# A change to a kernel

A Trainium2 kernel in raw Bass. Each change is traced through the code before it is run; then its result is given, and at the end why.

## The inputs

From the reference program:

~~~python
D_MODEL = 1024
BATCH = 1
SEQ = 256
DEPTH = 2
N_META = 16
BLOCK = 128
PAD = BLOCK - N_META
ROPE_THETA = 10000.0
NORM_EPS = 1e-6
MASK_VALUE = -1e30
MLA_HEADS = 8
MLA_Q_LORA = 256
MLA_KV_LORA = 128
MLA_NOPE = 64
MLA_ROPE = 32
MLA_V = 64
MLA_QK = MLA_NOPE + MLA_ROPE
SB_HEADS = 8
SB_HEAD_DIM = 64
DIFF_HEADS = 4
DIFF_HEAD_DIM = 64
DIFF_V_DIM = 2 * DIFF_HEAD_DIM
N_BRANCHES = 3
MLA_OUT = MLA_HEADS * MLA_V
SB_OUT = SB_HEADS * SB_HEAD_DIM
DIFF_QK = DIFF_HEADS * 2 * DIFF_HEAD_DIM
DIFF_OUT = DIFF_HEADS * DIFF_V_DIM
BRANCH_WIDTH = MLA_OUT + SB_OUT + DIFF_OUT
D_FF = 4 * D_MODEL
IN_SIZES = (MLA_Q_LORA, MLA_KV_LORA, MLA_ROPE,
            SB_OUT, SB_OUT, SB_OUT,
            DIFF_QK, DIFF_QK, DIFF_OUT,
            N_BRANCHES * D_MODEL)
IN_COLS = sum(IN_SIZES)
MOBA_HEAD_DIM = 128
MOBA_HEADS = D_MODEL // (2 * MOBA_HEAD_DIM)
MOBA_BLOCK = 256
MOBA_TOPK = 3
MOBA_QBLOCK = 32
GLA_DV = 128
GLA_HEADS = D_MODEL // (2 * GLA_DV)
GLA_DK = GLA_DV // 2
def setup_inputs(seed=0):
    out = dict(first_inputs(seed))
    for name, value in second_inputs(seed + 1).items():
        if name != "x":
            out[name + "_2"] = value
    return out
def setup_inputs(seed=0):
    import zlib
    import numpy as np
    out = dict(_drawn_inputs(seed))
    spreads = {}
    factors = {'mla_cq_norm_g': 8.0,
     'mla_ckv_norm_g': 6.136,
     'mla_q_norm_g': 8.0,
     'mla_k_norm_g': 7.693,
     'diff_q_norm_g': 3.447,
     'diff_k_norm_g': 3.57,
     'diff_out_norm_g': 3.11,
     'gate_b': 6.011,
     'rpe_bias_2': 10.772,
     'ev_gk_b_2': 8.0,
     'ev_norm_2': 27.923,
     'od_a_log_2': 3.989,
     'od_norm_2': 34.313}
    for name, (base, spread) in spreads.items():
        noise = np.random.default_rng([zlib.crc32(name.encode()), seed]).standard_normal(out[name].shape)
        drawn = base * np.exp(spread * noise) if base else spread * noise
        out[name] = __import__('jax').numpy.asarray(drawn.astype(out[name].dtype))
    for name, factor in factors.items():
        out[name] = (out[name] * factor).astype(out[name].dtype)
    return out
~~~

## The kernel

This version passes the check below. Parts that the changes do not touch are left out, as marked.

~~~python
import math
from contextlib import contextmanager
import numpy as np
import concourse.bass as bass
from concourse import mybir
F32 = mybir.dt.float32
ALU = mybir.AluOpType
ACT = mybir.ActivationFunctionType
AX = mybir.AxisListType.X
P = 128
D = 1024
DC = D // P
SEQ = 256
META = 16
T = META + SEQ
DEPTH = 2
# ... lines 17 to 19 left out
TILES = [(0, META), (META, P), (META + P, P)]
# ... lines 21 to 29 left out
CH = 64
# ... lines 31 to 33 left out
FOUR, HALVES, MOST = (0, 1, 2, 3), (0, 0, 1, 1), (0, 0, 0, 1)
# ... lines 35 to 51 left out
    for t, (t0, n) in enumerate(TILES):
# ... lines 53 to 74 left out
def shape_constants():
# ... lines 76 to 117 left out
    first = 2 * len(HALVES[::2])
# ... lines 119 to 129 left out
    at, out = 0, {}
# ... lines 131 to 151 left out
def dense_parts():
    def wide(name, index, c0, n, rows=D, step=256, r0=0):
        return [(name, index, r0, rows, c0 + s * step, step) for s in range(n)]
    parts = []
    for L in range(DEPTH):
# ... lines 157 to 177 left out
DENSE = dense_parts()
# ... lines 179 to 184 left out
class Done:
    def __init__(self, nc, name, known):
        self.sem, self.n, self.known = nc.alloc_semaphore(name), 0, known.get(name, {})
        self.at, self.turns, self.loop = {}, {}, None
    def up(self, instruction, *what):
        instruction.then_inc(self.sem, 1)
        self.n += 1
        if what:
            self.at[what] = self.n
        return self.n
    def mark(self, *what):
        self.at[what] = self.n
    def of(self, *what):
        return self.known.get(what, 1)
# ... lines 199 to 205 left out
class Ring:
# ... lines 207 to 210 left out
    def landed(self, n):
        return self.ready[n % self.depth], 16 * (n // self.depth + 1)
def advance(steps, n):
    for _ in range(n):
        next(steps, None)
def run(steps):
    for _ in steps:
        pass
def take_turns(parts):
    while parts:
        parts = [p for p in parts if next(p, "end") != "end"]
def build(nc, io, out_ap, known):
    te, ve, ac, po, sp = nc.tensor, nc.vector, nc.scalar, nc.gpsimd, nc.sync
    sb = nc.alloc_sbuf_tensor
    PS = nc.alloc_psum_tensor("PS", [P, 8, 512], F32)
# ... lines 226 to 231 left out
    X, H = sb("X", [P, DC, T], F32), sb("H", [P, DC, T], F32)
# ... lines 233 to 235 left out
    ST = sb("ST", [P, 512], F32)
    EPSC = sb("EPSC", [P, 4], F32)
    ARENA_N = 19608
    AR = sb("AR", [P, ARENA_N], F32)
    WD, WM = sb("wdense", [P, 4, WSLOT], F32), sb("wmoe", [P, 6, WSLOT], F32)
# ... lines 241 to 243 left out
    dense = Ring(WD, 4, [nc.alloc_semaphore(f"dense_landed{s}") for s in range(4)])
    experts_landed = [[nc.alloc_semaphore(f"experts_landed{r}_{L}") for r in range(RING)] for L in range(DEPTH)]
# ... lines 246 to 253 left out
    POS = Done(nc, "po_done", known)
    dense_at = known.get("dense_at", {})
    bank_of = {}
    def flat(a, n, *dims):
        ap = a[:, 0:n]
        if len(dims) == 1:
            return ap.rearrange("p (a b) -> p a b", a=dims[0])
        if len(dims) == 2:
            return ap.rearrange("p (a b c) -> p a b c", a=dims[0], b=dims[1])
        return ap
    def area(at, *dims):
        n = int(np.prod(dims))
        assert at + n <= ARENA_N, (at, n)
        return flat(AR[:, at:at + n], n, *dims[:-1])
    def cst(name, parts=P):
        a, w = CONST_AT[name]
        return CST[0:parts, a:a + w]
# ... lines 271 to 279 left out
    def ps(*what):
        return PS[:, bank_of.get(what, 0), :]
    ident, ones = cst("ident"), cst("ones")
    ONE = EPSC[:, 2:3]
    S = SEQ
    X2, H2 = X[:, :, META:T], H[:, :, 0:S]
# ... lines 286 to 288 left out
    BR = area(0, 12, T)
    A0 = 12 * T
    SQX, LTMP = area(32 * T, DC, T), area(A0 + DC * T, 2, 64)
    WORK, CQ, KR = area(A0, 4800), area(A0 + 4800, 3, T), area(A0 + 4800 + 3 * T, 3, 32)
    A1 = A0 + 4800 + 3 * T + 96
    QTM, KTM, VTM = area(A1, 3, 8, 96), area(A1 + 2304, 3, 8, 96), area(A1 + 4608, 3, 8, 64)
    QT, KT = area(A1 + 6144, 8, T), area(A1 + 6144 + 8 * T, 8, T)
    SQK = flat(wm_flat, 8 * T, 8)
    SVT = flat(wm_flat[:, 8 * T:], 1536, 3, 8)
    A2 = A1 + 8 * T + 1536
    DQ, DK, DV = area(A2, 3, 8, 64), area(A2 + 1536, 3, 8, 64), area(A2 + 3072, 3, 4, 128)
    DQT, DKT = area(A2 + 4608, 4, T), area(A2 + 4608 + 4 * T, 4, T)
    ROPE_D = WM[:, ADA + 1:ADA + 3].rearrange("p s w -> p (s w)")
# ... lines 302 to 308 stand in the diff
    MIXED_AT += [wm_flat[:, (ADA + 2) * WSLOT + D + 512 * j:(ADA + 2) * WSLOT + D + 512 * j + 512] for j in range(2)]
    MIXED_AT += [AR[:, A1 + 4624 + 512 * j:A1 + 4624 + 512 * j + 512] for j in range(3)]
    MIXED = [[x.rearrange("p (k w) -> p k w", k=4) for x in MIXED_AT[4 * j:4 * j + 4]] for j in range(2)]
    FF_AT = [[j for j, d in enumerate(DENSE) if d[0] == "w_ff1" and d[1] == L][0] for L in range(DEPTH)]
    def quarters(n):
        w = WD[:, n % 4, :].rearrange("p (k w) -> p k w", k=DC)
        return [w[:, 4 * k:4 * k + 4, P * f:P * f + P] for k in range(2) for f in range(2)]
    def halves(L):
        lo = META if L == DEPTH - 1 else 0
# ... lines 318 to 325 stand in the diff
    def asked(L):
        return SEGS if L < DEPTH - 1 else SEGS[:2]
    def wide(L):
        return SW if L < DEPTH - 1 else SW - META
    def in_turn(*order):
        for steps, n in order:
            for _ in range(n):
                yield next(steps, None)
    def beside_sb(dq, dk, dv, rope_dq, rope_dk, gate, dqt, dkt):
# ... lines 335 to 342 left out
    def odd_order(ba, qkv, silu, qk, p0, p1, v0, v1, gate, gated, chunks, out):
        return in_turn((ba, 1), (qkv, 1), (ba, 1), (qkv, 1), (ba, 1), (qkv, 1), (ba, 1), (qkv, 2), (p0, 1), (p1, 1), (silu, 1), (p0, 1), (qkv, 1), (p0, 1),
                       (p1, 1), (silu, 1), (qkv, 1), (p1, 1), (qkv, 1), (silu, 1), (qkv, 1), (silu, 1), (qkv, 3),
                       (silu, 1), (qkv, 1), (silu, 1), (qkv, 3), (silu, 1), (qkv, 1), (silu, 1), (qk, 1), (qkv, 1), (qk, 1),
                       (qk, 1), (qk, 1), (qkv, 1), (qk, 1), (qk, 1), (qk, 1), (qkv, 1), (qk, 1), (qk, 1), (qk, 1),
                       (qkv, 1), (qk, 1), (qk, 1), (qkv, 1), (p0, 1), (p1, 1), (qkv, 1), (p0, 1), (p1, 1), (qkv, 1),
                       (p0, 1), (p1, 1), (silu, 1), (gate, 1), (silu, 1), (silu, 1),
                       (p0, 1), (p1, 1), (silu, 1), (gate, 1), (p0, 1), (p1, 1), (v0, 1),
                       (p0, 1), (p1, 1), (gate, 1), (p0, 1), (p1, 1), (v1, 1), (gate, 1),
                       (p0, 1), (p1, 1), (gate, 1), (p0, 1), (p1, 1), (gate, 1),
                       (p0, 1), (p1, 1), (gate, 1), (p0, 1), (p1, 1), (gate, 1),
                       (p0, 1), (p1, 1), (gated, 1), (p0, 1), (p1, 1), (gated, 1), (p0, 1), (chunks, 1), (p1, 1),
                       (chunks, 2), (out, 1), (chunks, 2), (out, 1), (chunks, 1), (out, 2), (chunks, 2), (out, 1), (chunks, 1), (out, 2),
                       (chunks, 2), (out, 1), (chunks, 1), (out, 5))
    F, RL = area(0, 32, T), area(32 * T, 8, T)
    SQF = area(0, DC, T)
    WA = [WORK[:, SW * j:SW * (j + 1)] for j in range(8)]
    PT0 = [WORK[:, 8 * SW + j * 656:8 * SW + j * 656 + T] for j in range(2)]
    PT1 = [WORK[:, 8 * SW + j * 656 + T:8 * SW + (j + 1) * 656] for j in range(2)]
    E_MIX, E_MQ, E_MK, E_MV = area(0, DC, S), area(2048, 4, S), area(3072, 4, S), area(4096, 2, 512)
    E_GQ, E_GK, E_GV, E_GG = area(5120, 2, S), area(5632, 2, S), area(6144, 2, 512), area(7168, 4, S)
    E_GL, E_RB, E_RPB, E_BIAS = area(8192, S), area(8448, 4, 512), area(10496, 4, P), area(11008, 4, 384)
    E_PB = [area(12544 + 384 * j, 384) for j in range(2)]
    E_PT = [area(8448 + 384 * j, 384) for j in range(4)]
    E_LG, E_BC, E_KE, E_QE, E_KN = [area(14080 + 512 * j, 2, S) for j in range(5)]
    E_DL, E_KNT, E_OG = area(16640, 2, 4), area(16648, 2, S), area(17160, 4, S)
    E_ATM, E_STA = area(18184, 4, 2, CH), area(18696, 2, P)
    skew = nc.dram_tensor("skew", (P, 4, 512), F32, kind="Internal").ap()
    O_MIX, O_GATE, O_KV, O_QC = area(0, DC, S), area(2048, 8, S), area(4096, 16, S), area(8192, 8, S)
    O_BA, O_BETA, O_GD, O_SP, O_EA = (area(10240, 2, 16), area(10272, 2, 8), area(10288, 2, 8), area(10304, 2, 8),
                                     area(10320, 8))
# ... lines 374 to 380 left out
    CHUNKS = [(0, 0), (0, 1), (1, 0), (1, 1)]
    HALF = [slice(0, CH), slice(CH, P)]
    O_Q, O_K, O_V = area(8192, 4, 8, CH), area(4096, 4, 8, CH), area(6144, 4, 8, CH)
    O_FOURS = [x[:, :, 4 * q:4 * q + 4, :] for x in (O_Q, O_K, O_V) for q in range(2)]
    O_HALVES = [area(4 * S * j, 4, 4, CH) for j in range(2)]
# ... lines 386 to 428 left out
    def summed(c):
# ... lines 430 to 450 left out
        before = done.n
# ... lines 452 to 458 left out
    def tensor_program():
        PE, VE, AC = PES[0], VES[0], ACS[0]
# ... lines 461 to 480 left out
        def take(k, w):
            n = uses[0]
            uses[0] += 1
            te.wait_ge(*dense.landed(n))
            return dense.slot(n, k, w)
        def used(n=None):
# ... lines 487 to 494 left out
        def feature_steps(what, src, kc, width, n_slots, readers, fresh=None, first=0):
# ... lines 496 to 538 left out
        def scores(*parts):
            banks = [bank(what, VE) for what, qT, kT in parts]
            segments = asked(parts[0][0][1])
            for t, (at, w) in segments:
                t0 = TILES[t][0]
# ... lines 544 to 566 left out
        def first_layer(L):
            lo = META if L == DEPTH - 1 else 0
            o = bank(("x square sums", L), AC)
            def add_x_square(c):
                if L == 0:
                    te.wait_ge(AC.sem, AC.of("x squared", c // 4))
                elif c % 2 == 0:
                    q = max(2, c // 2)
                    te.wait_ge(AC.sem, AC.of("ff2 squared", L - 1, q))
                return mm(o[:, 0:T], ones, SQX[:, c, :], start=c == 0, stop=c == DC - 1)
            def first_column(c):
                if L == 0:
                    te.wait_ge(VE.sem, VE.of("gx", c))
                else:
                    te.wait_ge(VE.sem, VE.of("ff2 gx", c))
# ... lines 582 to 613 left out
            te.wait_ge(AC.sem, AC.of("cq squared", L, 0))
            column_sums(("cq square sums", L, 0), [WORK[:, T * j:T * (j + 1)] for j in range(2)], T)
            advance(sb_qk, 1)
            te.wait_ge(AC.sem, AC.of("cq squared", L, 1))
# ... lines 618 to 730 left out
            te.wait_ge(AC.sem, AC.of("o squared", L))
# ... lines 732 to 741 left out
            def add_square(c):
                te.wait_ge(AC.sem, AC.of("x2 squared", L, c))
                return mm(squares[:, 0:T - lo], ones, SQF[:, c, 0:T - lo], start=c == 0, stop=c == DC - 1)
            for c, _ in enumerate(feature_steps(("attended", L), MG[:, :, lo:T], DC, T - lo, 4, lambda j: VE, ("merged", L))):
# ... lines 746 to 748 left out
            for q in range(2):
                o = bank(("c by rows", L, q), AC)
                for k in range(4):
                    m = mm(o[:, k * P:(k + 1) * P], CA[:, 4 * q + k:4 * q + k + 1].broadcast_to([P, P]), ident)
                PE.up(m, "c by rows", L, q)
# ... lines 754 to 756 left out
                for done, label in owed[b]:
                    te.wait_ge(done.sem, done.of(*label))
                owed[b] = []
            n0 = uses[0]
            assert n0 == FF_AT[L]
            t0, t1, width = halves(L)
            def seven_products(n, p, rows, sums, first, last, accumulated, *label):
                b11, b12, b21, b22 = quarters(n0 + n)
                m1, m2, m3, m4 = MIXED[n % 2]
# ... lines 766 to 778 stand in the diff
                        if n == 0 and at < 3:
# ... lines 780 to 785 stand in the diff
                if n > 1:
                    te.wait_ge(VE.sem, VE.of("ff1 joined", L, n - 2))
                seven_products(n, n % 2, H, [x[:, 3, :, 0:width] for x in (S_ONE, S_TWO, S_FOUR)], True, True, False, "ff used", L, n)
            for n in range(16):
                i, r = n // 4, n % 4
# ... lines 791 to 797 stand in the diff
            te.wait_ge(VE.sem, VE.of("ff2 joined", L, 2))
            for b in (3, 4, 5):
                owed[b] = [(VE, ("ff2 ends", L))]
            turn[0] += (6 - turn[0]) % 8
        def layer_norm(what, x, steps, behind=1):
            o = bank((what, "sums"), VE)
            held.append(bank_of[(what, "sums")])
            def add_sum(c):
                te.wait_ge(VE.sem, VE.of(*x, c))
                return mm(o[:, 0:S], ones, X2[:, c, :], start=c == 0, stop=c == DC - 1)
            for c, _ in enumerate(steps):
# ... lines 809 to 815 left out
            for c in range(DC):
                te.wait_ge(AC.sem, AC.of(what, "squared", c))
                m = mm(o[:, 0:S], ones, LN_SQ[:, c, :], start=c == 0, stop=c == DC - 1)
            PE.up(m, what, "square sums")
        def norm_heads(what, n, scratch):
            for j in range(n):
                te.wait_ge(AC.sem, AC.of(*what, "squared", j))
# ... lines 823 to 826 left out
        def even_mixer():
# ... lines 828 to 830 left out
            for k in range(DC):
                te.wait_ge(VE.sem, VE.of("ff2 h", k))
                m = mm(o[0:16, 0:S], slot[:, k, :], H[:, k, 0:S], start=k == 0, stop=k == DC - 1)
            PE.up(m, "gl")
            used()
            run(feature_steps(("gq",), H, DC, S, 1, both))
            run(feature_steps(("gk",), H, DC, S, 1, both))
# ... lines 838 to 939 left out
            def mixed():
# ... lines 941 to 955 left out
        def odd_mixer():
# ... lines 957 to 989 left out
            def qk_norms():
                for j in range(4):
                    yield
                    te.wait_ge(AC.sem, AC.of("odd qk", "squared", j))
# ... lines 994 to 1096 left out
            def out():
                for n in range(4):
                    yield
                    te.wait_ge(AC.sem, AC.of("odd", "squared", n))
# ... lines 1101 to 1110 left out
        def moe_layer(L):
# ... lines 1112 to 1218 left out
            def gate_up(kind, slots, what, fresh=False):
                for g in range(2):
                    w = [slots(g, x).rearrange("p (k w) -> p k w", k=DC) for x in sorted(set(kind))]
                    for k in range(DC):
                        if fresh and g == 0 and k % 4 == 0:
                            te.wait_ge(AC.sem, AC.of("first x", L, k // 4))
# ... lines 1225 to 1337 left out
        def moe_end(L, turns, last_down):
            te.wait_ge(VE.sem, VE.of("last weights", L))
# ... lines 1340 to 1344 left out
            def last_sums():
                for c in range(DC):
                    if c == 0:
                        te.wait_ge(VE.sem, VE.of("last ye", L))
                    if c == 4:
                        te.wait_ge(AC.sem, AC.of("last ye", L))
# ... lines 1351 to 1356 left out
        for L in range(DEPTH):
# ... lines 1358 to 1361 left out
        PE, VE, AC = PES[1], VES[1], ACS[1]
# ... lines 1363 to 1365 left out
        PE, VE, AC = PES[2], VES[2], ACS[2]
        moe_end(1, turns, last_down)
    def vector_program():
        PE, VE, AC = PES[0], VES[0], ACS[0]
        def own():
            ve.wait_ge(VE.sem, VE.so_far())
# ... lines 1372 to 1374 left out
        def rms_apply(what, dst, src, n, width, gain):
            ve.wait_ge(AC.sem, AC.of(*what, "scale"))
# ... lines 1377 to 1396 left out
        def norm_rope(what, TMt, gain, d, nope, cos, sin, work, L):
# ... lines 1398 to 1401 left out
            ve.wait_ge(AC.sem, AC.of("rope squared", what, L))
            VE.up(ve.tensor_reduce(sc1, sq, AX, ALU.add), "rope sums", what, L)
            yield
            ve.wait_ge(AC.sem, AC.of("rope scale", what, L))
# ... lines 1406 to 1453 left out
        def first_layer(L):
# ... lines 1455 to 1459 left out
            ve.wait_ge(AC.sem, AC.of("x", L, "scale"))
# ... lines 1461 to 1489 left out
            ve.wait_ge(POS.sem, POS.of("mla zeroed", L))
# ... lines 1491 to 1549 left out
            for h in range(SB_H + 1):
# ... lines 1551 to 1568 left out
                if h == 0:
                    ve.wait_ge(POS.sem, POS.of("diff zeroed", L))
# ... lines 1571 to 1591 left out
            for h in range(DF_H + 1):
                if h < DF_H:
# ... lines 1594 to 1596 left out
                    s0, s1 = 20 * par + 6, 20 * par + 16
                    p1, p2 = WA[2 * par], WA[2 * par + 1]
                    own()
                    n = len(asked(L))
                    VE.up(ve.tensor_scalar(ST[:, s1:s1 + n], ST[:, s1:s1 + n], LAM[:, 5:6], None, ALU.mult))
                    for j, (t, (o, w)) in enumerate(asked(L)):
                        own()
                        VE.up(ve.tensor_scalar(p2[:, o:o + w], p2[:, o:o + w], ST[:, s1 + j:s1 + j + 1], None, ALU.mult))
                        own()
                        VE.up(ve.scalar_tensor_tensor(p1[:, o:o + w], p1[:, o:o + w], ST[:, s0 + j:s0 + j + 1], p2[:, o:o + w],
# ... lines 1607 to 1620 left out
            o4 = BR[:, 8:8 + DF_H, :]
            ve.wait_ge(AC.sem, AC.of("o scale", L))
            sq = WORK[:, 0:DF_H * T].rearrange("p (a b) -> p a b", a=DF_H)
            VE.up(ve.scalar_tensor_tensor(o4, o4, LAM[:, 6:7], sq, ALU.mult, ALU.mult), "o normed", L)
            run(merge)
            if L == 0:
                ve.wait_ge(AC.sem, AC.of("c sigmoid"))
                VE.up(ve.tensor_tensor(CA[:], CA[:], COLS[:, COL_AT["c_2"][0]:COL_AT["c_2"][0] + DC], ALU.mult), "c")
            t0, t1, width = halves(L)
# ... lines 1630 to 1643 stand in the diff
                VE.up(ve.tensor_tensor(s1, a21, a22, ALU.add))
                own()
                VE.up(ve.tensor_tensor(a21, a11, a21, ALU.subtract))
# ... lines 1647 to 1667 stand in the diff
                VE.up(ve.tensor_tensor(X[:, c, lo:T], X[:, c, lo:T], ps(*what)[:, 0:T - lo], ALU.add), *what)
                own()
                VE.up(ve.tensor_scalar(H[:, c, lo:T], X[:, c, lo:T], col("ln2_g", 8 * L + c), None, ALU.mult), "h2", L, c)
                if c in (4, 6):
                    mixed(c // 2 - 2)
            VE.mark("h2", L)
            own()
            sums(H, 3, "ff1 sums", L)
            ve.wait_ge(AC.sem, AC.of("c by rows", L, 1))
# ... lines 1677 to 1689 stand in the diff
                if r == 3:
# ... lines 1691 to 1698 stand in the diff
            ve.wait_ge(AC.sem, AC.of("x2", L, "scale"))
            for i in range(4):
                at = lambda a, w: slice(48 * L + 24 + 6 * i + a, 48 * L + 24 + 6 * i + a + w)
                for r in range(3):
                    if 4 * i + r + 18 < 32:
                        mixed(4 * i + r + 18)
# ... lines 1705 to 1720 stand in the diff
                        VE.up(ve.tensor_scalar(GX[:, c, :], X[:, c, :], col("ln1_g", DC + c), None, ALU.mult), "ff2 gx", c)
                    if L == DEPTH - 1:
                        VE.up(ve.tensor_scalar(H[:, c, 0:S], X[:, c, lo:T], MOD[:, 0, 8 + c:9 + c], MOD[:, 0, c:c + 1], ALU.mult, ALU.add), "ff2 h", c)
            VE.mark("ff2 ends", L)
            own()
        def norms_with_modulations():
            edges = (("mix", 0, 0, 3), ("ffn", 0, 1, 0), ("mix", 1, 1, 3))
            own()
            for e, (n, l, L, which) in enumerate(edges):
# ... lines 1730 to 1736 left out
            for n, k in (("mix", 16), ("ffn", 8)):
                for part in "gb":
                    a = cols(f"ln_{n}_{part}_2", 0, k)
                    VE.up(ve.tensor_scalar(a, a, ALPHA, None, ALU.mult))
        def layer_norm(what):
            ve.wait_ge(PE.sem, PE.of(what, "sums"))
            own()
            for c in range(DC):
                VE.up(ve.scalar_tensor_tensor(X2[:, c, :], ps(what, "sums")[:, 0:S], -1.0 / D, X2[:, c, :], ALU.mult, ALU.add),
                      what, "centred", c)
            VE.mark(what, "sums")
            ve.wait_ge(AC.sem, AC.of(what, "scale"))
            for c in range(DC):
                VE.up(ve.tensor_tensor(X2[:, c, :], X2[:, c, :], ST[:, 0:S], ALU.mult), what, "normed", c)
# ... lines 1751 to 1755 left out
        def norm_heads(what, fours):
            for j, (z, gain) in enumerate(fours):
                ve.wait_ge(AC.sem, AC.of(*what, "scale", j))
# ... lines 1759 to 1888 left out
        def odd_mixer():
# ... lines 1890 to 1893 left out
            fours, halves = O_FOURS, O_HALVES
# ... lines 1895 to 1936 left out
            def qk_norms():
                for j in range(4):
                    yield
                    yield
                    ve.wait_ge(AC.sem, AC.of("odd qk", "scale", j))
# ... lines 1942 to 2017 left out
            def chunks():
                decayed = odd_tiles(0)[1]
                for n, (t, u) in enumerate(CHUNKS):
# ... lines 2021 to 2031 left out
                    if n < 2:
                        t1, u1 = CHUNKS[n + 1]
                        last = odd_tiles(t1)[0].rearrange("q (h p) c -> q p h c", p=2)[:, :, :, CH * u1 + CH - 1:CH * u1 + CH]
# ... lines 2035 to 2039 left out
            def out():
                for n, (t, u) in enumerate(CHUNKS):
                    tok = slice(t * P + CH * u, t * P + CH * u + CH)
                    mixed, gate = [x.rearrange("q (h p) s -> q p h s", p=2)[:, :, :, tok] for x in (O_MIX, O_GATE)]
                    ve.wait_ge(AC.sem, AC.of("odd", "squared", n))
# ... lines 2045 to 2050 left out
                    ve.wait_ge(AC.sem, AC.of("odd", "scale", n))
# ... lines 2052 to 2241 left out
        def moe_end(L, last_weights):
            last_weights()
            VE.mark("last weights", L)
            ve.wait_ge(PE.sem, PE.of("last down", L, 0))
            VE.up(ve.tensor_copy(M_YE[0], PS[:, B_D[0], :]), "last ye", L)
            for c in range(DC):
                ve.wait_ge(PE.sem, PE.of("summed", L, c // 2))
# ... lines 2249 to 2258 left out
        for L in range(DEPTH):
            first_layer(L)
        for L, q in ((0, 4), (1, 1), (1, 4)):
# ... lines 2262 to 2266 left out
        PE, VE, AC = PES[1], VES[1], ACS[1]
# ... lines 2268 to 2270 left out
        PE, VE, AC = PES[2], VES[2], ACS[2]
        moe_end(1, last_weights)
    def scalar_program():
        PE, VE, AC = PES[0], VES[0], ACS[0]
        Copy, Exp, Ln, Square, Abs, Sigmoid = ACT.Copy, ACT.Exp, ACT.Ln, ACT.Square, ACT.Abs, ACT.Sigmoid
        def own():
            if AC.n:
                ac.wait_ge(AC.sem, AC.so_far())
        def act(dst, src, f, bias=0.0, scale=1.0):
            return ac.activation(dst, src, f, bias=bias, scale=scale)
# ... lines 2281 to 2283 left out
        def inverse_root(what, sums, width, n, power=-0.5):
# ... lines 2285 to 2303 left out
        def norm_rope(what, TMt, d, work, L, between=iter(())):
# ... lines 2305 to 2326 left out
        def first_layer(L):
# ... lines 2328 to 2340 left out
            ac.wait_ge(POS.sem, POS.of("mla zeroed", L))
# ... lines 2342 to 2400 left out
            for h in range(SB_H + 1):
                if h < SB_H:
# ... lines 2403 to 2406 left out
                    AC.up(act(e, e, Exp, scale=-1.0))
# ... lines 2408 to 2411 left out
                if h == 0:
                    ac.wait_ge(POS.sem, POS.of("diff zeroed", L))
# ... lines 2414 to 2416 left out
            def gates_opened(br, *parts):
                ac.wait_ge(VE.sem, VE.of("gate", L, 8 * br + 6))
                own()
                for c, n in parts:
# ... lines 2421 to 2440 left out
            AC.up(act(sq, BR[:, 8:8 + DF_H, :], Square), "o squared", L)
            for h in range(DF_H):
                what = ("o square sums", L, h)
                ac.wait_ge(PE.sem, PE.of(*what))
                AC.up(act(sq[:, h, :], ps(*what)[:, 0:T], Ln, EPSC[:, 0:1], 1.0 / P), *what)
            own()
            AC.up(act(sq, sq, Exp, scale=-0.5), "o scale", L)
            for c in range(DC):
                ac.wait_ge(VE.sem, VE.of("attended", L, c))
                AC.up(act(SQF[:, c, 0:T - lo], X[:, c, lo:T], Square), "x2 squared", L, c)
# ... lines 2451 to 2466 stand in the diff
                AC.up(act(LN_SQ[:, c, :], X2[:, c, :], Square), what, "squared", c)
            ac.wait_ge(PE.sem, PE.of(what, "square sums"))
            AC.up(act(ST[:, 0:S], ps(what, "square sums")[:, 0:S], Ln, EPSC[:, 1:2], 1.0 / D), what, "square sums")
            own()
            AC.up(act(ST[:, 0:S], ST[:, 0:S], Exp, scale=-0.5), what, "scale")
            for c in range(DC):
                ac.wait_ge(VE.sem, VE.of(what, "normed", c))
                AC.up(act(dst[:, c, :], X2[:, c, :], ACT.Identity, shift(c), gain(c)), *label, c)
        def modulated(e, *label):
            return (H2, lambda c: AFF[:, e, 0, c:c + 1], lambda c: AFF[:, e, 1, c:c + 1]) + label
        def norm_heads(what, fours, scratch, n, whole):
            for j, z in enumerate(fours):
                sq = scratch[j % 2]
                ac.wait_ge(VE.sem, VE.of(*whole(j)))
                AC.up(act(sq, z, Square), *what, "squared", j)
# ... lines 2482 to 2488 left out
                AC.up(act(sq, sq, Exp, scale=-0.5), *what, "scale", j)
        def even_mixer():
# ... lines 2491 to 2496 left out
            def moba():
                def exps(h):
                    p, s = E_PB[h % 2], 10 * (h % 2)
                    ac.wait_ge(VE.sem, VE.of("moba max", h))
                    for j, (o, n) in enumerate(((0, P), (P, 2 * P))):
                        AC.up(ac.activation(p[:, o:o + n], p[:, o:o + n], Exp, bias=ST[:, s + j:s + j + 1], scale=1.0,
                                            accum_out=ST[:, s + 2 + j:s + 3 + j]))
# ... lines 2504 to 2518 left out
            def gla():
# ... lines 2520 to 2527 left out
                last = E_BC.rearrange("p a (n c) -> p a n c", c=CH)[:, :, :, CH - 1]
# ... lines 2529 to 2560 left out
        def odd_mixer():
            fours, halves = O_FOURS, O_HALVES
# ... lines 2563 to 2672 left out
        def moe_layer(L):
# ... lines 2674 to 2683 left out
            ac.wait_ge(PE.sem, PE.of("first x", L, 0))
# ... lines 2685 to 2687 left out
            ac.wait_ge(PE.sem, PE.of("first x", L, 1))
# ... lines 2689 to 2711 left out
        def moe_end(L):
            ac.wait_ge(PE.sem, PE.of("last down", L, 1))
            AC.up(act(M_YE[1], PS[:, B_D[1], :], Copy), "last ye", L)
# ... lines 2715 to 2724 left out
        for j in range(2):
            ac.wait_ge(x_loads[j], 16)
            AC.up(act(SQX[:, 4 * j:4 * j + 4, :], X[:, 4 * j:4 * j + 4, :], Square), "x squared", j)
        ac.wait_ge(cols_load, 16)
        for L in range(DEPTH):
# ... lines 2730 to 2733 left out
        PE, VE, AC = PES[1], VES[1], ACS[1]
# ... lines 2735 to 2737 left out
        PE, VE, AC = PES[2], VES[2], ACS[2]
        moe_end(1)
    def gpsimd_program():
        PE, VE, AC = PES[0], VES[0], ACS[0]
        for L in range(DEPTH):
            if L:
                po.wait_ge(VE.sem, VE.of("ff2 ends", L - 1))
            po.wait_ge(PE.sem, PE.of("x square sums", L))
            POS.up(po.memset(QTM, 0.0))
            POS.up(po.memset(KTM, 0.0), "mla zeroed", L)
            po.wait_ge(PE.sem, PE.of("mla", L, MLA_H - 1, "out"))
            POS.up(po.memset(DQ, 0.0))
            POS.up(po.memset(DK, 0.0), "diff zeroed", L)
            for n in range(32):
                po.wait_ge(*dense.landed(FF_AT[L] + n))
                if n == 0:
                    po.wait_ge(VE.sem, VE.of("o normed", L))
                elif n == 1:
# ... lines 2756 to 2763 stand in the diff
        po.wait_ge(skew_stored, 16)
        for h in range(4):
            for o, n, c0 in ((255, P, 0), (127, 2 * P, P)):
                src = bass.AP(tensor=skew.tensor, offset=512 * h + o, ap=[[4 * 512 - 1, P], [1, n]])
                po.dma_start(E_BIAS[:, h, c0:c0 + n], src).then_inc(skew_loaded, 16)
        def moe_layer(L):
            PE, VE, AC = PES[L], VES[L], ACS[L]
            if L == 0:
                po.wait_ge(VE.sem, VE.of("even mix"))
            else:
                po.wait_ge(PE.sem, PE.of("odd o", 1, 1, 1))
            POS.up(po.memset(M_XT, 0.0), "tokens zeroed", L)
            for t in range(2):
                po.wait_ge(AC.sem, AC.of("ht", L, t, 1))
                po.dma_start(tokens[L][t * P:(t + 1) * P], M_HT[:, t, :]).then_inc(tokens_stored[L], 16)
            po.wait_ge(POS.sem, POS.of("tokens zeroed", L))
            po.wait_ge(tokens_stored[L], 32)
            def fetch(column):
                po.indirect_dma_start(M_XT, None, tokens[L],
                                      bass.IndirectOffsetOnAxis(M_IX[:, column:column + 1], 0), bounds_check=SEQ - 1,
                                      oob_is_err=False).then_inc(tokens_landed[L], 16)
            def numbers_made():
                po.wait_ge(numbered[L], 1)
                po.sem_clear(numbered[L])
            po.wait_ge(first_numbered[L], 1)
            fetch(1)
            with po.Fori(0, fetches(UNITS) - 1) as i:
                numbers_made()
                fetch(0)
            po.wait_ge(VE.sem, VE.of("turns", L))
            turns = po.value_load(NTI[0:1, L:L + 1], min_val=1, max_val=1 + NOV // 2)
            with po.Fori(0, turns) as i:
                numbers_made()
                fetch(0)
        for L in range(DEPTH):
            moe_layer(L)
    def sync_program():
        loads = [0]
        def load(count):
            for n in range(loads[0], loads[0] + count):
                if n >= dense.depth:
                    epoch, use = dense_at.get(n - dense.depth, (0, 1))
                    sp.wait_ge(PES[epoch].sem, use)
                rows, columns = DENSE[n][3], DENSE[n][5]
                size = rows // P * columns
                sp.dma_start(WD[:, n % dense.depth, 0:size], io["dense"][n, :, 0:size]).then_inc(dense.ready[n % dense.depth], 16)
            loads[0] += count
        def ada_load(L, i, first):
            for s in range(ADA):
                sp.dma_start(WM[:, s], io["ada"][L, 3 * (first + i) + s]).then_inc(ada_landed[s], 16)
        def tables():
            for j in range(2):
                sp.dma_start(X[:, 4 * j:4 * j + 4, :], io["xT"][:, 4 * j:4 * j + 4, :]).then_inc(x_loads[j], 16)
            load(2)
            sp.dma_start(CST[:, 2 * P:CONST_N], io["const"][:, 2 * P:]).then_inc(table_loads, 16)
            sp.dma_start(ROWS[:], io["rows"].partition_broadcast(P)).then_inc(table_loads, 16)
# ... lines 2820 to 2823 left out
        def first_layer(L):
# ... lines 2825 to 2828 left out
            for i in range(4):
# ... lines 2830 to 2834 left out
                else:
                    sp.wait_ge(VE.sem, VE.of("ff1 ada", L, i - 1))
                ada_load(L, i, 0)
            for i in range(4):
                load(4)
                if i == 0:
                    sp.wait_ge(VE.sem, VE.of("ff1 ends", L))
                else:
                    sp.wait_ge(VE.sem, VE.of("ff2 ada", L, i - 1))
# ... lines 2844 to 2848 left out
        def moe_layer(L, count, mixer_ends):
# ... lines 2850 to 2856 left out
            def used(which, x, label):
# ... lines 2858 to 2864 left out
            while n < len(LOADS):
# ... lines 2866 to 2874 left out
                if n >= RING:
                    w0, u0, x0 = LOADS[n - RING]
                    sp.wait_ge(PE.sem, used(w0, x0, ("unit", L, u0 + (w0 == 2))))
# ... lines 2878 to 2887 left out
            with sp.Fori(0, turns) as i:
                for j, (which, u, x) in enumerate(gate_up_loads(UNITS - 1, HALVES) + down_loads(UNITS - 2, HALVES)):
                    src = weights_at(L, entry(i * 4 + (4 * u + 2 * x)))[which]
                    sp.wait_ge(PE.sem, before[j] + per * i + (i >= 1) * max(0, used(which, x, ("more", L)) - per - before[j]))
# ... lines 2892 to 2897 left out
        for L in range(DEPTH):
# ... lines 2899 to 2902 left out
        sp.wait_ge(PES[1].sem, PES[1].of("last down", 0, 1))
# ... lines 2904 to 2922 left out
def kernel(**inputs):
# ... lines 2924 to 2948 left out
    _, known = program({})
    nc, _ = program(known)
# ... lines 2951 to 2953 left out
~~~

## The check

Each version is built for the chip and then run in the instruction-level simulator with its race detector on. The run must end, and the outputs must be finite and agree with the reference within bounds. A version can fail by a data race, a semaphore race, a deadlock, NaN or inf, wrong values, a read of memory that it has not written, or a refusal by the build. The simulator fills memory that was never written with NaN and refuses most reads of bytes that still belong to an earlier tile.

## Change 1, to the kernel above

~~~diff
--- before.py
+++ after.py
@@ -302,7 +302,7 @@
     A3 = A0 + 4800
     GATES = [flat(wm_flat[:, 2 * WSLOT:2 * WSLOT + 12 * T], 12 * T, 12), area(A3, 12, T)]
     MG, TM = area(A3 + 12 * T, DC, T), area(A3 + 20 * T, T)
-    GX, SCALED = area(A1 + 6160, DC, T), area(A3 + 18 * T + 96, 2, T)
+    GX = area(A1 + 6160, DC, T)
     S_ONE, S_TWO = area(32 * T + 8 * T, 4, 4, T // 2), area(A1 + 6160 + 8 * T, 4, 4, T // 2)
     S_FOUR = flat(wm_flat[:, ADA * WSLOT:], 8 * T, 4, 4)
     MIXED_AT = [wm_flat[:, ADA * WSLOT + 8 * T + 512 * j:ADA * WSLOT + 8 * T + 512 * j + 512] for j in range(3)]
@@ -318,8 +318,12 @@
         mid = (lo + T) // 2
         return slice(lo, mid), slice(mid, T), mid - lo
     def seven(p, width):
-        places = [(0, 0), (0, 1), (1, 2), (2, 0), (1, 0), (0, 2), (1, 1)]
+        places = [(0, 0), (0, 1), (2, 1), (2, 0), (1, 0), (0, 2), (1, 1)]
         return [PS[:, 3 * p + b, at * width:(at + 1) * width] for b, at in places]
+    def joined_at(n, width):
+        return flat(AR[:, 32 * T + n % 3 * 5 * (T // 2):], 5 * width, 5)
+    def added_at(L, width):
+        return flat(H.rearrange("p c t -> p (c t)"), 5 * width, 5) if L < DEPTH - 1 else joined_at(0, width)
     def gates(c, n=1):
         return GATES[c // 12][:, c % 12:c % 12 + n, :]
     BESIDE_MLA, BESIDE_SB, BESIDE_DF = (2, 1, 1, 1, 1, 1, 1, 1, 1), (4, 4, 4, 4, 4, 5, 4, 7, 6), (2, 2, 2, 1, 1)
@@ -766,13 +770,15 @@
                 s1, s2, s4 = sums
                 o = seven(p, width)
                 a11, a12, a22 = rows[:, 0:4, t0], rows[:, 4:8, t0], rows[:, 4:8, t1]
-                parts = ((1, b11, a11), (2, b21, a12), (4, m4, a22), (5, m1, s1), (7, m3, rows[:, 0:4, t1]), (6, m2, s2), (3, b22, s4))
+                parts = [(1, b11, a11), (2, b21, a12), (6, m2, s2), (4, m4, a22), (5, m1, s1), (7, m3, rows[:, 0:4, t1]), (3, b22, s4)]
+                if n == 0:
+                    parts = parts[0:2] + parts[3:6] + parts[2:3] + parts[6:]
                 te.wait_ge(*dense.landed(n0 + n))
                 for at, b, x in parts:
-                    if at == 4:
+                    if at == (6 if n else 4):
                         te.wait_ge(VE.sem, VE.of("mixed", L, n))
                     if at == 7:
-                        te.wait_ge(POS.sem, POS.of("mixed 3", L, n))
+                        te.wait_ge(POS.sem, POS.of("mixed", L, n))
                     if n == 0 and at == 5:
                         te.wait_ge(VE.sem, VE.of("ff1 sums", L))
                     for k in range(4):
@@ -780,6 +786,8 @@
                             te.wait_ge(VE.sem, VE.of("h2", L, 4 * (at - 1) + k))
                         begins = at in (1, 5, 4) or not accumulated
                         m = mm(o[at - 1], b[:, k, :], x[:, k, :], start=first and k == 0 and begins, stop=last and k == 3)
+                    if at == 6 and last:
+                        PE.up(m, *label, "first")
                 PE.up(m, *label)
                 dense_at[n0 + n] = (0, PE.n)
             for n in range(16):
@@ -791,7 +799,7 @@
                 if r == 0:
                     te.wait_ge(VE.sem, VE.of("ff1 joined", L, 14 + i) if i < 2 else VE.of("ff2 joined", L, i - 2))
                 if i == 0:
-                    te.wait_ge(VE.sem, VE.of("ff2 sums", L, r))
+                    te.wait_ge(POS.sem, POS.of("ff2 sums", L, r))
                 seven_products(16 + n, i % 2, F[:, 8 * r:8 * r + 8, :], [x[:, r, :, 0:width] for x in (S_ONE, S_TWO, S_FOUR)],
                                r == 0, r == 3, True, "ff used", L, 16 + n)
             uses[0] += 32
@@ -1630,14 +1638,12 @@
             def mixed(n):
                 b11, b12, b21, b22 = quarters(FF_AT[L] + n)
                 m1, m2, _, m4 = MIXED[n % 2]
-                ve.wait_ge(*dense.landed(FF_AT[L] + n))
+                ve.wait_ge(POS.sem, POS.of("mixed 1", L, n))
                 if n > 1:
                     ve.wait_ge(PE.sem, PE.of("ff used", L, n - 2))
-                VE.up(ve.tensor_tensor(m1, b12, b11, ALU.subtract))
-                own()
                 VE.up(ve.tensor_tensor(m2, b22, m1, ALU.subtract))
                 own()
-                VE.up(ve.tensor_tensor(m4, m2, b21, ALU.subtract), "mixed", L, n)
+                VE.up(ve.tensor_tensor(m4, b21, m2, ALU.subtract), "mixed", L, n)
             def sums(rows, at, *label):
                 a11, a12, a21, a22 = rows[:, 0:4, t0], rows[:, 4:8, t0], rows[:, 0:4, t1], rows[:, 4:8, t1]
                 s1, s2, s4 = [x[:, at, :, 0:width] for x in (S_ONE, S_TWO, S_FOUR)]
@@ -1647,21 +1653,19 @@
                 VE.up(ve.tensor_tensor(s2, s1, a11, ALU.subtract))
                 own()
                 VE.up(ve.tensor_tensor(s4, a12, s2, ALU.subtract), *label)
-            def joined(p, out, *label):
-                p1, p2, p3, p4, p5, p6, p7 = seven(p, width)
-                c11, c12, c21, c22 = out[:, 0, t0], out[:, 1, t0], out[:, 0, t1], out[:, 1, t1]
-                VE.up(ve.tensor_copy(c12, p1))
-                own()
-                VE.up(ve.tensor_tensor(c11, c12, p2, ALU.add))
-                VE.up(ve.tensor_tensor(c12, c12, p6, ALU.add))
-                own()
-                VE.up(ve.tensor_tensor(c21, c12, p7, ALU.add))
-                own()
-                VE.up(ve.tensor_tensor(c12, c12, p5, ALU.add))
-                VE.up(ve.tensor_tensor(c22, c21, p5, ALU.add))
-                own()
-                VE.up(ve.tensor_tensor(c12, c12, p3, ALU.add))
-                VE.up(ve.tensor_tensor(c21, c21, p4, ALU.subtract), *label)
+            def joined(p, z, *label):
+                ve.wait_ge(AC.sem, AC.of(*label, "first"))
+                twice = lambda x: x.unsqueeze(1).broadcast_to([P, 2, width])
+                pairs = lambda b, at: PS[:, 3 * p + b, at * width:(at + 2) * width].rearrange("p (a w) -> p a w", a=2)
+                _, _, _, _, p5, _, p7 = seven(p, width)
+                own()
+                VE.up(ve.tensor_tensor(z[:, 0:2, :], twice(z[:, 4, :]), pairs(0, 1), ALU.add))
+                own()
+                VE.up(ve.tensor_tensor(z[:, 2, :], z[:, 1, :], p7, ALU.add))
+                own()
+                VE.up(ve.tensor_tensor(z[:, 3:5, :], z[:, 1:3, :], twice(p5), ALU.add))
+                own()
+                VE.up(ve.tensor_tensor(z[:, 2:4, :], z[:, 2:4, :], pairs(2, 0), ALU.add), *label)
             for c in range(8):
                 what = ("attended", L, c)
                 ve.wait_ge(PE.sem, PE.of(*what))
@@ -1677,13 +1681,8 @@
             for n in range(16):
                 i, r = n // 4, n % 4
                 ve.wait_ge(PE.sem, PE.of("ff used", L, n))
-                if n > 3:
-                    ve.wait_ge(AC.sem, AC.of("ff1 squared", L, n - 4))
-                joined(n % 2, RL[:, 2 * r:2 * r + 2, :], "ff1 joined", L, n)
+                joined(n % 2, joined_at(n, width), "ff1 joined", L, n)
                 mixed(n + 2)
-                if r == 0 and i:
-                    ve.wait_ge(AC.sem, AC.of("ff1 squared", L, n - 1))
-                    sums(F[:, 8 * i - 8:8 * i, :], i - 1, "ff2 sums", L, i - 1)
                 at = lambda a, w: slice(i * 6 + 48 * L + a, i * 6 + 48 * L + a + w)
                 if r:
                     ada_part(r - 1, 16 * (8 * L + 1 + i), at)
@@ -1691,8 +1690,6 @@
                     VE.mark("ff1 ada", L, i)
                     ada_bias(at)
             VE.mark("ff1 ends", L)
-            ve.wait_ge(AC.sem, AC.of("ff1 squared", L, 15))
-            sums(F[:, 24:32, :], 3, "ff2 sums", L, 3)
             if L == DEPTH - 1:
                 VE.up(ve.tensor_scalar(MOD[:, 0, 8:16], MOD[:, 0, 8:16], 1.0, None, ALU.add))
             own()
@@ -1705,16 +1702,21 @@
                     ada_part(r, 16 * (8 * L + 5 + i), at)
                 VE.mark("ff2 ada", L, i)
                 ada_bias(at)
-                x = X[:, 2 * i:2 * i + 2, lo:T]
                 ve.wait_ge(PE.sem, PE.of("ff used", L, 16 + 4 * i + 3))
-                own()
-                joined(i % 2, SCALED, "ff2 joined", L, i)
+                z = added_at(L, width)
+                joined(i % 2, z, "ff2 joined", L, i)
                 if 4 * i + 3 + 18 < 32:
                     mixed(4 * i + 3 + 18)
                 own()
-                VE.up(ve.tensor_tensor(SCALED[:, :, lo:T], SCALED[:, :, lo:T], ST[:, 0:T - lo].unsqueeze(1).broadcast_to([P, 2, T - lo]), ALU.mult))
-                own()
-                VE.up(ve.tensor_tensor(x, x, SCALED[:, :, lo:T], ALU.add), "ff2 summed", L, i)
+                by_halves = lambda x: x.rearrange("p (a w) -> p a w", a=2)
+                scale = by_halves(ST[:, 0:T - lo])
+                parts = (z[:, 0:3:2, :], z[:, 3:5, :])
+                for y in parts:
+                    VE.up(ve.tensor_tensor(y, y, scale, ALU.mult))
+                own()
+                for j, y in enumerate(parts):
+                    x = by_halves(X[:, 2 * i + j, lo:T])
+                    VE.up(ve.tensor_tensor(x, x, y, ALU.add), "ff2 summed", L, i)
                 own()
                 for c in (2 * i, 2 * i + 1):
                     if L == 0:
@@ -2451,16 +2453,32 @@
             for q in range(2):
                 copy(("c by rows", L, q), CROW[:, 512 * q:512 * q + 512], ps("c by rows", L, q))
             inverse_root(("x2", L), ("x2 square sums", L), T - lo, D, -1.0)
+            t0, t1, width = halves(L)
+            def squared(n):
+                z, by_halves = joined_at(n, width), lambda x: x.rearrange("p (a w) -> p a w", a=2)
+                ac.wait_ge(VE.sem, VE.of("ff1 joined", L, n))
+                AC.up(act(z, z, ACT.Relu))
+                own()
+                AC.up(act(by_halves(F[:, 2 * n, lo:T]), z[:, 0:3:2, :], Square))
+                AC.up(act(by_halves(F[:, 2 * n + 1, lo:T]), z[:, 3:5, :], Square), "ff1 squared", L, n)
             for n in range(16):
-                r = RL[:, 2 * (n % 4):2 * (n % 4) + 2, lo:T]
-                ac.wait_ge(VE.sem, VE.of("ff1 joined", L, n))
-                AC.up(act(r, r, ACT.Relu))
-                own()
-                AC.up(act(F[:, 2 * n:2 * n + 2, lo:T], r, Square), "ff1 squared", L, n)
+                ac.wait_ge(PE.sem, PE.of("ff used", L, n, "first"))
+                own()
+                AC.up(act(joined_at(n, width)[:, 4, :], seven(n % 2, width)[0], Copy), "ff1 joined", L, n, "first")
+                if n:
+                    squared(n - 1)
+            squared(15)
+            for i in range(4):
+                ac.wait_ge(PE.sem, PE.of("ff used", L, 16 + 4 * i + 3, "first"))
+                if i:
+                    ac.wait_ge(VE.sem, VE.of("ff2 summed", L, i - 1))
+                own()
+                AC.up(act(added_at(L, width)[:, 4, :], seven(i % 2, width)[0], Copy), "ff2 joined", L, i, "first")
+                if i and L < DEPTH - 1:
+                    AC.up(act(SQX[:, 2 * i - 2:2 * i, :], X[:, 2 * i - 2:2 * i, :], Square), "ff2 squared", L, i - 1)
             if L < DEPTH - 1:
-                for i in range(4):
-                    ac.wait_ge(VE.sem, VE.of("ff2 summed", L, i))
-                    AC.up(act(SQX[:, 2 * i:2 * i + 2, :], X[:, 2 * i:2 * i + 2, :], Square), "ff2 squared", L, i)
+                ac.wait_ge(VE.sem, VE.of("ff2 summed", L, 3))
+                AC.up(act(SQX[:, 6:8, :], X[:, 6:8, :], Square), "ff2 squared", L, 3)
         def layer_norm(what, dst, gain, shift, *label):
             for c in range(DC):
                 ac.wait_ge(VE.sem, VE.of(what, "centred", c))
@@ -2756,8 +2774,22 @@
                     po.wait_ge(VE.sem, VE.of("attended", L, 4))
                 else:
                     po.wait_ge(PE.sem, PE.of("ff used", L, n - 2))
-                b12, b22 = quarters(FF_AT[L] + n)[1::2]
-                POS.up(po.tensor_tensor(MIXED[n % 2][2], b22, b12, ALU.subtract), "mixed 3", L, n)
+                b11, b12, b21, b22 = quarters(FF_AT[L] + n)
+                POS.up(po.tensor_tensor(MIXED[n % 2][0], b12, b11, ALU.subtract), "mixed 1", L, n)
+                POS.up(po.tensor_tensor(MIXED[n % 2][2], b22, b12, ALU.subtract), "mixed", L, n)
+                if n in (5, 9, 13, 17):
+                    i = (n - 5) // 4
+                    t0, t1, width = halves(L)
+                    rows = F[:, 8 * i:8 * i + 8, :]
+                    a11, a12, a21, a22 = rows[:, 0:4, t0], rows[:, 4:8, t0], rows[:, 0:4, t1], rows[:, 4:8, t1]
+                    s1, s2, s4 = [x[:, i, :, 0:width] for x in (S_ONE, S_TWO, S_FOUR)]
+                    po.wait_ge(AC.sem, AC.of("ff1 squared", L, 4 * i + 3))
+                    POS.up(po.tensor_tensor(s1, a21, a22, ALU.add))
+                    po.wait_ge(POS.sem, POS.n)
+                    POS.up(po.tensor_tensor(a21, a11, a21, ALU.subtract))
+                    POS.up(po.tensor_tensor(s2, s1, a11, ALU.subtract))
+                    po.wait_ge(POS.sem, POS.n)
+                    POS.up(po.tensor_tensor(s4, a12, s2, ALU.subtract), "ff2 sums", L, i)
         po.wait_ge(VE.sem, VE.of("even rb", 2))
         po.wait_ge(AC.sem, AC.of("even rb", 3))
         po.dma_start(skew, E_RB).then_inc(skew_stored, 16)
~~~

### Trace

1. The hunks in order.
- h1: `SCALED` is removed.
- h2: p3 moves from place (1,2) to (2,1). New `joined_at` starts at `AR` 32T + (n%3)·680. New `added_at` lies over `H` (L=0) or `joined_at(0)` (L=1).
- h3: PE product order becomes 1,2,6,4,5,7,3, with n=0 reordered; the "mixed" waits move.
- h4: new PE increment "first" after product 6.
- h5: "ff2 sums" is waited on `POS`.
- h6: `m1` leaves VE; `m4` changes sign.
- h7: `joined` works on a five-row `z`.
- h8, h9: the AC waits and `sums(F...)` leave VE.
- h10: the ff2 tail uses `z`.
- h11: AC copies p1 into `z[:,4]`, then Relu and Square.
- h12: GpSimd makes `m1`, `m3` and the ff2 sums.

2. PSUM layout, with T=272 and width 136 (L=0) or 128 (L=1). Bank 3p holds p1, p2, p6 at columns 0, 1, 2. Bank 3p+1 holds p5, p7. Bank 3p+2 holds p4, p3. The largest extent is 3·136 = 408 ≤ 512. So `pairs(0, 1)` = [p2, p6] and `pairs(2, 0)` = [p4, p3].

3. Written-bits for ff2 (`accumulated`): `begins = at in (1, 5, 4)`. Call n=0 belongs to ff1, so ff2 always runs 1,2,6,4,5,7,3. Product 1 precedes 2 and 6 in bank 3p, 5 precedes 7, and 4 precedes 3 in bank 3p+2. The Trainium skill, "PSUM — Partial Sum Buffer", allows a single first flag per bank with later groups on disjoint columns. This layout has that form. In ff1 each product's four matmuls finish before the next start in that bank, so only finished groups lose their bits.

4. Arithmetic.
- z0 = p1+p2 = c11; z1 = p1+p6.
- z2 = z1+p7.
- z3 = z1+p5; z4 = z2+p5 = c22.
- z2 += p4; z3 += p3 = c12.
- `m4 = b21 - m2` negates p4, so z2 equals the old `c21 - p4`.
- `z[:, 0:3:2]` = [c11, c21] is feature 0 over t0, t1, and `z[:, 3:5]` = [c12, c22] is feature 1. This agrees with the old `out`.
- z4 is read in the first instruction and rewritten in the third, with `own()` between. Each instruction has one PSUM input.

5. Bank conflict: can AC read bank 3p while PE writes it? "first" follows product 6, and 1, 2, 6 are the only writers of bank 3p, also in the n=0 order 1,2,4,5,7,6,3. The later products go to 3p+1 and 3p+2. VE reads bank 3p only after `AC.of(*label, "first")`. PE reuses the set at n+2 behind "ff1 joined" n, which follows AC's copy. In ff2 the "first" mark is set only when `last` (r=3), and AC waits on `16 + 4 * i + 3`. No two engines meet on a bank.

6. The `joined_at` ring has three slots ending at 32T+2040, below `S_ONE` at 32T+2176.
- AC order: copy 0, copy 1, squared 0, copy 2, squared 1, copy 3.
- Copy n into slot n%3 follows squared(n−3), and the `own()` before the copy covers it.
- VE's write of slot n waits on AC copy n, whose count lies above squared(n−3); this replaces the removed `n - 4` wait.
- In ff2 at L=1, slot 0 is written at i=0 after squared(15) plus `own()`, and for i>0 behind "ff2 summed" i−1.

7. `added_at` over `H` at L=0. PE's ff1 reads of `H` finish before "ff used" 19 "first", since matmuls complete in order. The `GX` branch runs at L=0, and `H` is written in the tail only at L=1, where `z` lies in `AR`. All five rows are written before the scale is applied. `SQX` (32T..40T) overlaps the ring, but in the ff2 tail AC writes it only at L=0, after squared(15) and `own()`.

8. The `MIXED` buffers.
- GpSimd writes `m1` for n≥2 behind "ff used" n−2. VE's read of the old `m1` made `m2`, which PE waited for through "mixed" n−2, so that read is covered.
- PE reads `m1` at product 5 after the VE "mixed" wait, and VE waited on "mixed 1".
- VE's weight reads are covered, because GpSimd waited on `dense.landed` before "mixed 1".
- The reload of `WD` follows PE's last increment, which lies behind both "mixed" labels.
- For n=0 and 1, `m1` is `MIXED_AT[0]` and `[4]`, in the `wm_flat` area. VE formerly wrote them at c=4 and c=6, behind PE "attended" 4 and 6. GpSimd now writes them behind "o normed" and VE "attended" 4. `MIXED_AT[0]` lies next to `S_FOUR`. Its earlier tenant could be `GATES[0]` (from 2·WSLOT) or `ROPE_D`. WSLOT, ADA, `merge` and line 308 are left out, so the overlap cannot be formed.
- On VE, "o normed" precedes `run(merge)`. If `m1` overlapped the gates, that wait would not cover it.

9. GpSimd sums.
- `s1` is written, then `po.wait_ge(POS.sem, POS.n)`, then `a21 = a11 - a21` and `s2 = s1 - a11`. These two are independent: `s2` reads `s1` and `a11`, neither of which the `a21` line writes. A second wait precedes `s4`.
- PE reads the rewritten `a21` after "ff2 sums", which lies behind the second wait.
- Slot 3 of the `S_*` buffers is read by PE throughout ff1. It is rewritten at n=17 behind "ff1 squared" 15, which follows "ff1 joined" 15 and "ff used" 15.
- All operands are in SBUF, so they are legal on GpSimd.
- Slots 0–2 are first written at n=5, 9 and 13, behind "ff1 squared" 3, 7 and 11. VE formerly did this behind the same labels.

10. Deadlock.
- GpSimd at n=5 waits on "ff used" 3, then on squared 3. That comes after AC copy 4, which needs PE n=4 product 6, hence VE "mixed" 4 and POS "mixed 1" 4, both already issued.
- Squared 3 needs joined 3, which VE does before mixed(5).
- At n=17, squared 15 needs joined 15, hence "ff used" 15 and copy 15, which are free. PE n=16 waits on "ff2 sums" 0 only. PE n=19 waits on "ff2 sums" 3, issued at n=17.
- VE runs mixed(18..20) before waiting on "ff used" 19. mixed(20) needs "ff used" 18, which is reachable. mixed(21) follows joined 0, and of VE's work PE n=21 needs only that.
- AC copy i waits on "ff2 summed" i−1, which VE reaches without AC copy i. No cycle is found.

11. Neighbours in h10. The two multiplies write disjoint rows, and `own()` precedes the adds. "ff2 summed" is marked twice, and the later count stands, so it covers both adds. On AC the `SQX` Square follows the copy, behind the same VE wait, and does not touch `H`.

12. Weighing. The layout, flags, signs, ring and wait graph all close on printed lines. The riskiest new access is GpSimd's write of `m1` at n=0 and n=1, which now comes earlier than VE's did. It is guarded by `po.wait_ge(VE.sem, VE.of("o normed", L))` and `VE.of("attended", L, 4)`, and no printed line shows a live tenant there. The forecast is a pass, with a data race on that buffer as the main risk.

Verdict before the run: it passes the check (chance of passing: 62 in 100).

### Result

The version passed the check. It also gave the right result on a Trainium2 chip.

## Why change 1 passed

A near version failed with a data race:

~~~text
PsumBankConflict: PSUM bank conflict (core 0): Activation READ(PS) and the earlier PE WRITE(PS) both use PSUM bank 0, partitions 0-31, and nothing orders them: the earlier instruction is PE instruction #1247 and engine Activation is only synchronized with PE instructions through #1243.
Prior Instruction I-1676 :  PE Matmult wait:S[ve_done0]>=408 out=[dt.float32@PS_set+136:[[4096, 128], [1, 136]]] in=[dt.float32@H_set+1904:[[2176, 128], [1, 136]], dt.float32@wdense_set+5888:[[8192, 128], [1, 128]]] start_tensor_calc=False stop_tensor_calc=True tile_size=(128, 128) tile_position=(0, 0) 
[cut]
~~~

From that version to this one:

~~~diff
--- before.py
+++ after.py
@@ -771,8 +771,10 @@
                 o = seven(p, width)
                 a11, a12, a22 = rows[:, 0:4, t0], rows[:, 4:8, t0], rows[:, 4:8, t1]
-                parts = ((1, b11, a11), (2, b21, a12), (4, m4, a22), (5, m1, s1), (7, m3, rows[:, 0:4, t1]), (6, m2, s2), (3, b22, s4))
+                parts = [(1, b11, a11), (2, b21, a12), (6, m2, s2), (4, m4, a22), (5, m1, s1), (7, m3, rows[:, 0:4, t1]), (3, b22, s4)]
+                if n == 0:
+                    parts = parts[0:2] + parts[3:6] + parts[2:3] + parts[6:]
                 te.wait_ge(*dense.landed(n0 + n))
                 for at, b, x in parts:
-                    if at == 4:
+                    if at == (6 if n else 4):
                         te.wait_ge(VE.sem, VE.of("mixed", L, n))
                     if at == 7:
@@ -785,5 +787,5 @@
                         begins = at in (1, 5, 4) or not accumulated
                         m = mm(o[at - 1], b[:, k, :], x[:, k, :], start=first and k == 0 and begins, stop=last and k == 3)
-                    if at == 1 and last:
+                    if at == 6 and last:
                         PE.up(m, *label, "first")
                 PE.up(m, *label)
~~~

The weakest place is the new ScalarE copy `act(joined_at(n, width)[:, 4, :], seven(n % 2, width)[0], Copy)`. It reads p1 from PSUM while TensorE is still inside the same `seven_products` call. `places` puts p1, p2 and p6 in bank 3p. The rule is in the Trainium skill, "PSUM — Partial Sum Buffer": two engines must not use one bank × quadrant at once, even at different columns. The chip then raises a collision error and the reader can get wrong data.

Two things keep it right: the order 1, 2, 6 (at n=0: 1, 2, 4, 5, 7, 6, 3), and `if at == 6 and last: PE.up(m, *label, "first")`. The mark sits on the last matmul into bank 3p; later products go to banks 3p+1 and 3p+2.

The near version marked "first" at `at == 1`. Its message names an Activation read of bank 0, synchronized through PE #1243, against PE write #1247. That write, I-1676, has output offset 136 and width 136, which is p2's place (0, 1) at L=0. It carries `stop_tensor_calc=True` and reads `H` at 1904 = 7·272, so it is k=3 of product 2, four matmuls after the mark. The message is cut before the Activation instruction, but #1243 is the "first" mark on product 1, and the PSUM read that ScalarE issues behind that mark is the p1 copy. There p6 also came after the mark.

The trace in hindsight. The forecast was right. Step 5 decided it: products 1, 2 and 6 are the only writers of bank 3p, and "first" follows product 6 in both orders. One clause of step 8 is false: line 308 is not left out; it is the `MIXED_AT = [...]` line that closes the first hunk of the diff. The conclusions of the other steps hold. Step 8 rested on left-out lines (`WSLOT`, `ADA`, `merge`) and left open whether GpSimd's early write of `m1` at n=0 and n=1 meets a live tenant. The race detector found no such pair, and the chip run gave the right result. Step 12 ranked that write as the main risk; the risk that a run shows is the bank sharing of step 5.

To carry over. When a change lets another engine read a PSUM result before TensorE finishes a group of products, list every product placed in that bank and check that the awaited increment sits on the last matmul into the bank or on a later one, not merely on the product being read, unless TensorE waits for that read before it writes the bank again.
